# A change to a kernel

A Trainium2 kernel in raw Bass. Each change is traced through the code before it is run; then its result is given, and at the end why.

## The inputs

From the reference program:

~~~python
D_MODEL = 1024
BATCH = 1
SEQ = 256
DEPTH = 4
N_MIXERS = 3
N_A = (DEPTH + 2) // 3
N_B = (DEPTH + 1) // 3
N_C = DEPTH // 3
EPS = 1e-6
GM_CHUNK = 128
GM_GROUPS = 8
GM_INNER = 2 * D_MODEL
GM_GROUP_DIM = GM_INNER // GM_GROUPS
MLA_HEADS = 8
MLA_Q_RANK = D_MODEL // 4
MLA_KV_RANK = D_MODEL // 8
MLA_NOPE = 128
MLA_ROPE = 64
MLA_V = 128
ROPE_THETA = 10000.0
ATTN_BLOCK = 128
HG_HEADS = 8
HG_DK = 128
HG_DV = D_MODEL // HG_HEADS
HG_CHUNK = 64
FF_DIM = 2816
CONV_W = 3
DEPTH_2 = 2
D_MIX = D_MODEL
GROUP_DIM = 64
W_A = D_MIX // 4
W_SSD = D_MIX // 2
W_CONF = D_MIX - W_A - W_SSD
A_CONV = 3
SSD_HEAD_DIM = 64
SSD_HEADS = W_SSD // SSD_HEAD_DIM
SSD_GROUPS = 2
SSD_STATE = 128
SSD_CONV = 4
SSD_CHUNK = 128
SSD_XBC = W_SSD + 2 * SSD_GROUPS * SSD_STATE
CONF_KERNEL = 31
IN_COLS = 3 * W_A + W_SSD + SSD_XBC + SSD_HEADS + 2 * W_CONF
D_FF = ((8 * D_MODEL // 3 + 127) // 128) * 128
N_EXPERTS = 8
TOP_K = 2
D_FF_EXPERT = 7 * D_MODEL // 2
MOE_BLOCK = 128
EPS_2 = 1e-5
def setup_inputs(seed=0):
    out = dict(first_inputs(seed))
    for name, value in second_inputs(seed + 1).items():
        if name != "x":
            out[name + "_2"] = value
    return out
def setup_inputs(seed=0):
    import zlib
    import numpy as np
    out = dict(_drawn_inputs(seed))
    spreads = {}
    factors = {'conf_ln_g_2': 3.507,
     'conf_ln_b_2': 4.223,
     'norm_final_2': 8.125,
     'mla_q_norm_g': 3.006,
     'ssd_norm_w_2': 3.172,
     'norm_ffn_2': 2.934}
    for name, (base, spread) in spreads.items():
        noise = np.random.default_rng([zlib.crc32(name.encode()), seed]).standard_normal(out[name].shape)
        drawn = base * np.exp(spread * noise) if base else spread * noise
        out[name] = __import__('jax').numpy.asarray(drawn.astype(out[name].dtype))
    for name, factor in factors.items():
        out[name] = (out[name] * factor).astype(out[name].dtype)
    return out
~~~

## The kernel

This version passes the check below. Parts that the changes do not touch are left out, as marked.

~~~python
from contextlib import ExitStack
import concourse.bass as bass
from concourse import mybir
import numpy as np
F32 = mybir.dt.float32
I32 = mybir.dt.int32
ALU = mybir.AluOpType
ACT = mybir.ActivationFunctionType
AX_X = mybir.AxisListType.X
P = 128
TOK = 256
D = 1024
KD = D // P
# ... lines 14 to 17 left out
GM_INNER, GM_GROUPS = 2048, 8
KG = GM_INNER // P
HEADS = 8
Q_RANK, KV_RANK, NOPE, ROPE = 256, 128, 128, 64
# ... lines 22 to 39 left out
UP_CHUNKS = [(4, 512), (4, 512), (4, 512), (2, 256)]
UP_SLOTS, DOWN_SLOTS = 14, 7
# ... lines 42 to 51 left out
LEVELS = [128, 64, 32, 16, 8, 4, 2, 1]
NEG = -1e30
RING = 4
SLAB_TILES = 16
ADA_TILES = 6 * D // P
ADA_FIRST = 16
ADA_RING = 4
ADA_DEEP = 8
FIRST_PARTS = [(0, 2), (2, 4), (4, 6), (6, 7), (7, 8)]
SLABS = {
# ... lines 62 to 79 left out
class ExpertCounts:
    def __init__(self):
        self.slot, self.made, self.parts, self.bank_made, self.needs, self.number = {}, {}, {}, {}, {}, {}
        slot = made = parts = 0
        bank, held, n = {}, {}, 0
        for step in [None] + list(expert_order()) + ["end"]:
# ... lines 86 to 97 left out
            for kind, which in jobs:
                banks = {"gather": [6, 7][:(units_of(which) + 1) // 2], "flip": [6], "scatter": [7, 6, 7, 6]}[kind]
# ... lines 100 to 107 left out
    for kind, i in stages:
# ... lines 109 to 126 left out
def column_layout():
    at, n = {}, 0
# ... lines 129 to 137 left out
        at[name] = n
# ... lines 139 to 141 left out
CONST = {"ident": 0, "ones": P, "mean": 3 * P, "tri": 4 * P, "mask": 5 * P, "neg": 13 * P, "sel": 14 * P,
         "iota": 22 * P, "prior": 23 * P, "expert": 23 * P + 8, "base": 23 * P + 16,
         "nth": 23 * P + 16 + len(MORE), "fold": 23 * P + 16 + 2 * len(MORE),
         "first": 24 * P + 16 + 2 * len(MORE)}
# ... lines 146 to 149 left out
PAIR_PARTS = [(0, 4), (4, 8), (8, PAIRS)]
UP_SEVENS = {("sw_up", 0): range(3, KF), ("ff_up", DEPTH - 1): [m for m in range(3, 18) if m % 4 != 2]}
for layer in range(DEPTH - 1):
    UP_SEVENS["ff_up", layer] = (4, 7, 10, 13, 16)
# ... lines 154 to 161 stand in the diff
        self.seen = {}
        self.made = 0
    def tick(self):
        self.made += 1
        return self.sem
    def own(self, eng):
        eng.wait_ge(self.sem, self.made)
    def wait(self, eng, n=1):
        self.seen[eng] = self.seen.get(eng, 0) + n
        eng.wait_ge(self.sem, self.seen[eng])
# ... lines 172 to 175 left out
def build(nc, ins, out, stages=STAGES):
    order = program_order(stages)
    first_slab, n = {}, 0
    for sec in order:
        first_slab[sec] = n
        n += SLABS[sec[0]][0]
    with ExitStack() as ctx:
# ... lines 183 to 188 left out
        HT = sb("HT", [P, 2 * KD, TOK])
        H, T = HT[:, 0:KD, :], HT[:, KD:2 * KD, :]
        C = sb("C", [P, 4, 2, TOK])
        A = sb("A", [P, 32, TOK])
        B = sb("B", [P, 64, TOK])
        R = sb("R", [P, TOK])
        S = sb("S", [P, 2, TOK])
        dg = sb("dg", [P, 2, P])
        UW = sb("UW", [P, KD * (TOK + 4) + 2 * GM_GROUPS * P])
        U = UW[:, 0:KD * (TOK + 4)].rearrange("p (k t) -> p k t", k=KD)
        wsbs = UW[:, KD * (TOK + 4):KD * (TOK + 4) + 2 * GM_GROUPS * P]
# ... lines 200 to 213 left out
        ps = [ctx.enter_context(nc.psum_tensor(f"ps{i}", [P, 512], F32)) for i in range(8)]
# ... lines 215 to 217 left out
        ones = con[:, CONST["ones"]:CONST["ones"] + P]
# ... lines 219 to 239 left out
        slab_done = sem("slab_done")
        pe_done = Count(sem("pe_done"))
        free_act = sem("free_act")
# ... lines 243 to 247 left out
        dve_act = Count(sem("dve_act"))
        dve_pe = Count(sem("dve_pe"))
        h_ready = Count(sem("h_ready"))
# ... lines 251 to 284 left out
        put_together = Count(sem("put_together"))
# ... lines 286 to 339 left out
        hg_e = [B[:, 24 + 8 * n:32 + 8 * n, :] for n in range(3)]
# ... lines 341 to 350 left out
        v_tok = B[:, 0:16, :].rearrange("p (t a) c -> p t (a c)", t=2)
# ... lines 352 to 374 left out
        seven_s, up_s, (up_t,) = [[b.rearrange("p (n k c) -> p n k c", n=4, c=P) for b in bs] for bs in (
            (B[:, 54:62, :].rearrange("p a t -> p (a t)"), flat_c),
            (UW[:, 0:SLAB_TILES * P], UW[:, KD * (TOK + 4):KD * (TOK + 4) + SLAB_TILES * P]),
            (A[:, 22:30, :].rearrange("p a t -> p (a t)"),))]
# ... lines 379 to 381 left out
        gm_s = [b.rearrange("p (n k c) -> p n k c", n=4, c=P) for b in (B[:, 48:56, :].rearrange("p a t -> p (a t)"), flat_c)]
        H4 = H.rearrange("p (k j) (t c) -> p k j t c", j=2, t=2)
# ... lines 384 to 421 left out
        def bank_uses(name):
            n = SLABS[name][0]
            who = {"gm_in": "act", "mla_a": "act", "mla_qb": "act", "mla_kvb": "act", "hg_in": "act"}.get(name, "dve")
            banks = {"gm_out": 4, "ff_down": 3, "ff_last": 1, "sw_down": 3, "sw_last": 1, "mla_qb": 6}.get(name, n)
            return banks, who
        before, total = {}, dict(freed)
        for sec in order:
# ... lines 429 to 437 left out
            banks, who = bank_uses(sec[0])
# ... lines 439 to 442 left out
        def _(sp):
# ... lines 444 to 449 left out
            for k in range(KD):
                sp.dma_start(B[:, 8 * k:8 * k + 8, :].rearrange("p (q a) t -> p q (a t)", q=2), first_pairs[k])\
                  .then_inc(ada_first[k], 16)
                lo, hi = FIRST_PARTS[parts]
# ... lines 454 to 493 left out
            def slots(r, c, e):
                at = slots_before(r, c)
                first, count = (UP_SLOTS, DOWN_SLOTS) if c == "down" else (sum(n for n, _ in UP_CHUNKS[:c]), UP_CHUNKS[c][0])
# ... lines 497 to 536 left out
        def _(pool):
            pool.wait_ge(slab_done, RING)
            for q in range(ADA_LATE):
                if q >= ADA_RING:
                    pool.wait_ge(ada_used, ADA_FIRST + q - ADA_RING + 1)
                buf, ready, _ = ada_place(q)
                pool.dma_start(buf, ins["w_ada"][ADA_FIRST + q]).then_inc(ready, 16)
            for i in range(DEPTH - 1):
                pool.wait_ge(slab_done, first_slab[("ff_up", i)])
                pool.wait_ge(ada_used, (i + 1) * ADA_TILES)
                for n in range(ADA_TILES):
# ... lines 548 to 550 left out
                    buf, ready, _ = ada_place(q)
                    pool.dma_start(buf, ins["w_ada"][ADA_FIRST + q]).then_inc(ready, 16)
        @block.tensor
        def _(pe):
# ... lines 555 to 557 left out
            def banks_back(sec):
                pe.wait_ge(free_act, before[sec]["act"])
                pe.wait_ge(free_dve, before[sec]["dve"])
            def bank_wait(sec, m, r=0):
                _, who = bank_uses(sec[0])
                pe.wait_ge({"act": free_act, "dve": free_dve}[who], r + (before[sec][who] + m - 3))
            def pair(bank, slot, src, n=TOK):
                for j in range(2):
                    for k in range(KD):
                        last = mm(bank[:, j * n:(j + 1) * n], ring[:, slot, k * 256 + j * P:k * 256 + j * P + P],
                                  src[:, k, :], start=(k == 0), stop=(k == KD - 1))
                return last
# ... lines 570 to 577 left out
            def first_product(sec, shifted, sums):
# ... lines 579 to 581 left out
                for j in range(2):
                    bank = ps[5 * j]
# ... lines 584 to 596 left out
            def gemm(sec, slabs=None, behind=lambda: None):
                g0 = first_slab[sec]
                count = slabs or SLABS[sec[0]][0]
# ... lines 600 to 608 left out
                if rounds > 1:
                    with pe.Fori(0, rounds) as i:
                        for b in range(4):
                            slab_wait(g0 + s + b, i)
                            bank_wait(sec, s + b, i * 4)
                            pair(ps[b], (g0 + s + b) % RING, H).then_inc(slab_done, 1)
                    s += rounds * 4
                for t in range(s, count):
                    slab_wait(g0 + t)
                    bank_wait(sec, t)
                    pair(ps[t % 4], (g0 + t) % RING, H).then_inc(slab_done, 1)
            def gemm_deep(sec, src, kt, per_tile, tile_wait):
# ... lines 621 to 623 left out
                for m in range(4):
                    if m >= 2:
                        pe.wait_ge(free_dve, before[sec]["dve"] + m - 1)
                    for j in range(2):
                        bank = ps[7][:, 0:TOK] if m == 3 and j else ps[4 + m % 2][:, j * TOK:(j + 1) * TOK]
                        for part in range(per_tile):
                            g = g0 + s
                            slab_wait(g)
                            for k in range(per_slab):
                                kk = part * per_slab + k
                                if m == 0 and j == 0:
                                    tile_wait(kk)
                                last = mm(bank, ring[:, g % RING, k * P:(k + 1) * P], src[:, kk, :],
# ... lines 637 to 643 stand in the diff
                        (y, 0, w, 3, lambda k: summed(3, k)), (y, 2, sums, 0, lambda k: summed(0, k)),
                        (x, 3, sums, 1, lambda k: summed(1, k)), (y, 1, sums, 2, lambda k: summed(2, k)),
                        (x, 2, sums, 3, lambda k: values[:, k, 1, 1, :])]
                for n, (bank, at, stationary, kind, moving) in enumerate(jobs):
                    if n == 2 and wait_values:
                        values_summed.wait(pe)
# ... lines 650 to 656 stand in the diff
                g0 = first_slab[sec]
                for m in range(3):
                    pe.wait_ge(free_dve, before[sec]["dve"] + (m - 3))
                    for part, (lo, hi) in enumerate(PAIR_PARTS):
                        g = g0 + 3 * m + part
                        slab_wait(g)
                        if m == 0:
                            part_wait(lo, hi)
                        sevens(g, UP_PAIRS[m], seven_s[(3 * m + part) % 2], A4, lambda n, k: seven_t[:, n, k, :], lo, hi, PAIRS, m == 0)
            def gemm_up(sec):
                g0 = first_slab[sec]
                for t in range(1, KF):
                    g, bank = g0 + t, up_banks(t)[0]
# ... lines 670 to 673 left out
                    elif t == 1:
                        pair_as_made(ps[bank], g % RING).then_inc(slab_done, 1)
                    else:
                        pair(ps[bank], g % RING, H).then_inc(slab_done, 1)
# ... lines 678 to 689 left out
            def gemm_out(sec, src, tile_wait=None):
                g0 = first_slab[sec]
                for m in range(4):
# ... lines 693 to 695 left out
                    elif tile_wait is not None:
                        pe.wait_ge(free_act, before[sec]["act"] - 3 + m)
                    for j in range(2):
                        bank = ps[7][:, 0:TOK] if m == 3 and j else ps[m][:, j * TOK:(j + 1) * TOK]
# ... lines 700 to 711 left out
            def token_sums(col, tiles, wait=lambda n: None, bank=6):
# ... lines 713 to 729 left out
            def summed(bank=6):
                token_sums(0, [S[:, 0, :]], lambda n: sq_ready.wait(pe), bank).then_inc(stat_done.sem, 1)
            def norm(kind, i):
                _, shift, _, _, _ = norm_of(kind, i)
# ... lines 734 to 746 left out
            def two_norms():
                def sums():
                    token_sums(0, [S[:, 0, :]], lambda n: sq_ready.wait(pe))
                    token_sums(2, [S[:, 1, :]], lambda n: sq_ready.wait(pe)).then_inc(stat_done.sem, 1)
                first_product(("hy_in", 0), False, sums)
            def gmlp(i):
                j = i // 3
                sec, g0 = ("gm_in", j), first_slab[("gm_in", j)]
                if i == 0:
                    banks_back(sec)
                    for k in range(KD):
                        for n, (lo, _) in enumerate(FIRST_PARTS):
# ... lines 759 to 761 left out
                        for b in range(RING):
                            w = ring[:, b, k * 256:(k + 1) * 256]
                            for t in range(2):
                                a, v = (H[:, k, t * P:(t + 1) * P], w) if b else (w[:, t * P:(t + 1) * P], H[:, k, :])
                                last = mm(ps[b][:, t * TOK:(t + 1) * TOK], a, v, start=(k + t == 0),
                                          stop=(k == KD - 1 and t == 1))
                            if k == KD - 1:
                                last.then_inc(slab_done, 1)
                for m in range(1 if i else RING, GM_GROUPS + 1):
# ... lines 771 to 792 stand in the diff
                                act_pe.wait(pe)
                            if g >= 2:
                                sv_free.wait(pe)
                            for d in range(2):
                                for c in range(2):
                                    last = mm(ps[6 + g % 2][:, (2 * d + c) * P:(2 * d + c + 1) * P],
                                              v_tok[:, c, (2 * g + d) * P:(2 * g + d + 1) * P],
                                              ws_tok[:, c, g * P:(g + 1) * P], start=True, stop=True)
                            last.then_inc(pe_done.sem, 1)
# ... lines 802 to 809 left out
                for m in range(3):
                    for part, (lo, hi) in enumerate(GM_PARTS):
                        g = g0 + 2 * m + part
                        slab_wait(g)
                        if m == 0:
                            y_made.wait(pe, hi - lo)
# ... lines 816 to 824 left out
            def ffn(i):
                gemm_up(("ff_up", i))
                gemm_seven(("ff_down", i), lambda lo, hi: g_ready.wait(pe, 2 * (hi - lo)))
                gemm_last(("ff_last", i), A, before[("ff_down", i)]["dve"] + 1)
            def swiglu(_):
                gemm_up(("sw_up", 0))
                plain = UP_SEVENS["sw_up", 0][0]
                def part_wait(lo, hi):
                    if lo == 0:
                        pe.wait_ge(free_dve, before[("sw_up", 0)]["dve"] + plain)
                    g_ready.wait(pe, 2 * (hi - lo) - (0 if lo else plain))
                gemm_seven(("sw_down", 0), part_wait)
                gemm_last(("sw_last", 0), A, before[("sw_down", 0)]["dve"] + 1)
            def mla(i):
# ... lines 839 to 843 left out
                pe.wait_ge(free_act, before[("mla_a", 0)]["act"] + 1)
                for s in range(2):
                    g = first_slab[sec] + s
                    slab_wait(g)
                    for b in range(3):
# ... lines 849 to 855 left out
                        last.then_inc(slab_done if b == 2 else pe_done.sem, 1)
# ... lines 857 to 867 left out
                for b in range(4):
                    pe.wait_ge(free_act, before[("mla_qb", 0)]["act"] + 3 + b)
# ... lines 870 to 874 left out
                for b in range(4):
                    if b == 3:
                        pe.wait_ge(free_dve, before[sec]["dve"] + 1)
                    t, half = b // 2, b % 2
# ... lines 879 to 917 left out
            def hgrn(i):
# ... lines 919 to 925 left out
                def half(m, j):
# ... lines 927 to 985 left out
            def hybrid(i):
                sec, g0 = ("hy_in", i), first_slab[("hy_in", i)]
                a0, d0 = before[sec]["act"], before[sec]["dve"]
                def half(t, j):
# ... lines 990 to 1042 left out
                def outputs():
                    diff_made.skip(pe, 1)
                    dve_pe.wait(pe)
                    for q in range(4):
                        bank, c = ps[5 + 2 * (q // 2)], (q % 2) * TOK
# ... lines 1048 to 1086 left out
                for m in range(4):
# ... lines 1088 to 1090 left out
                    for j in range(2):
                        bank = ps[7][:, 0:TOK] if m == 3 and j else ps[m][:, j * TOK:(j + 1) * TOK]
# ... lines 1093 to 1103 left out
            def moe(_):
# ... lines 1105 to 1223 left out
                def down(r):
# ... lines 1225 to 1232 left out
                    for q in range(DOWN_SLOTS):
                        halves = loop and q == DOWN_SLOTS - 1
# ... lines 1235 to 1239 left out
                        for i in range(4):
# ... lines 1241 to 1245 left out
                            for u in range(nu):
                                for g in range(4):
                                    bank, col = (bank0 + u, 0) if loop else (bank0 + u // 2, (u % 2) * TOK)
# ... lines 1249 to 1278 left out
        def _(act):
            af = nc.scalar.activation
            ends = []
            def step(ins):
                ins.then_inc(act_step.tick(), 1)
                act_step.own(act)
            first = S[:, :, :].rearrange("p a t -> p (a t)")
            def evac(sec, func, dst):
                g0 = first_slab[sec]
                count = SLABS[sec[0]][0]
                y0_made.wait(act)
                af(dst(0), first, func).then_inc(free_act, 1)
                for t in range(1, min(4, count)):
                    act.wait_ge(slab_done, g0 + t + 1)
                    af(dst(t), ps[t][:, :], func).then_inc(free_act, 1)
# ... lines 1294 to 1296 left out
                if rounds > 1:
                    with act.Fori(0, rounds) as i:
                        for b in range(4):
                            act.wait_ge(slab_done, i * 4 + (g0 + b + 1))
                            af(dst(i * 4 + (b + 4)), ps[b][:, :], func).then_inc(free_act, 1)
                    s += rounds * 4
                g0 -= 4
                for t in range(s, count):
                    act.wait_ge(slab_done, g0 + t + 1)
                    af(dst(t), ps[t % 4][:, :], func).then_inc(free_act, 1)
# ... lines 1307 to 1310 left out
            def norm(kind, i):
                _, shift, _, _, _ = norm_of(kind, i)
# ... lines 1313 to 1338 left out
            def ada(_):
# ... lines 1340 to 1344 left out
            def gmlp(i):
                j = i // 3
                g0 = first_slab[("gm_in", j)]
                if i == 0:
                    act.wait_ge(slab_done, g0 + 1)
                else:
                    y0_made.wait(act)
# ... lines 1352 to 1365 stand in the diff
                root(small[:, 20:22], small[:, 18:20], GM_INNER).then_inc(act_done.tick(), 1)
                dve_act.wait(act)
                for c in range(2):
                    ins = af(ws_tok[:, c, :], wsbs[:, 0:GM_GROUPS * P], ACT.Identity, scale=small[:, 22 + c:23 + c])
                ins.then_inc(act_pe.tick(), 1)
                for m in range(2, GM_GROUPS):
                    gelu_u(m)
                pe_done.skip(act, 1 + GM_GROUPS)
            def ffn(i):
                sec = ("ff_up", i)
                g0 = first_slab[sec]
                f0 = before[sec]["dve"]
                for m in range(KF):
                    seven = m in UP_SEVENS[sec]
                    if seven:
                        put_together.wait(act)
# ... lines 1382 to 1388 left out
                    act.wait_ge(free_dve, f0 + m)
# ... lines 1390 to 1396 left out
                    else:
                        act.wait_ge(free_dve, f0 + m + 1)
# ... lines 1399 to 1403 left out
            def swiglu(_):
                g0 = first_slab[("sw_up", 0)]
                y0_made.wait(act)
                af(C[:, 0, 0, :], S[:, 0, :], ACT.Silu).then_inc(silu_done.sem, 1)
                for m in range(1, KF):
                    if m in UP_SEVENS["sw_up", 0]:
                        put_together.wait(act)
# ... lines 1411 to 1415 left out
            def mla(_):
# ... lines 1417 to 1425 left out
                ins.then_inc(free_act, 1)
# ... lines 1427 to 1430 left out
                halves_swapped(A[:, 4, :], ps[1][:, TOK:512]).then_inc(free_act, 1)
                g = first_slab[("mla_qb", 0)]
                for m in range(6):
                    if m % 3 == 2:
                        act.wait_ge(slab_done, g + m // 3 + 1)
                    else:
                        pe_done.wait(act)
# ... lines 1438 to 1442 left out
                    ins.then_inc(free_act, 1)
# ... lines 1444 to 1450 left out
                for b in range(4):
# ... lines 1452 to 1455 left out
                    af(B[:, 32 + 2 * b:34 + 2 * b, :].rearrange("p a t -> p (a t)"), [ps[4], ps[5], ps[7], ps[6]][b][:, :],
                       ACT.Identity, scale=small[:, 26 + b // 2:27 + b // 2]).then_inc(free_act, 1)
# ... lines 1458 to 1476 left out
            def hgrn(_):
# ... lines 1478 to 1487 left out
                def two(k):
                    return A[:, k:k + 2, :].rearrange("p a t -> p (a t)")
# ... lines 1490 to 1500 left out
                def take(n):
# ... lines 1502 to 1506 left out
                    else:
                        L = LEVELS[n]
# ... lines 1509 to 1609 left out
            def moe(_):
# ... lines 1611 to 1627 left out
                def rows(r):
                    nu, loop = units_of(r), not isinstance(r, int)
                    bank0, at = (4, 0) if loop else (y_bank[r], batch_at(r))
# ... lines 1631 to 1658 left out
        def _(dve):
            tt, ts, stt = nc.vector.tensor_tensor, nc.vector.tensor_scalar, nc.vector.scalar_tensor_tensor
            def step(ins):
                ins.then_inc(dve_step.tick(), 1)
                dve_step.own(dve)
# ... lines 1664 to 1671 left out
            def gather_squares(k, n, half=0, to=T):
                for t in range(k, k + n):
                    if t == 0:
                        continue
                    first = to[:, 0, :] if t == 1 else S[:, half, :]
# ... lines 1677 to 1684 left out
            def u_tiles(nxt, k, n):
                for t in range(k, k + n):
                    if nxt[0] == "final_1":
                        col = V("norm_mix_2", t)
                    else:
                        _, shift, gain, _, _ = norm_of(*nxt)
# ... lines 1691 to 1693 left out
            def next_columns(nxt):
                _, shift, gain, scale, _ = norm_of(*nxt)
# ... lines 1696 to 1699 left out
            def sums_of_values(a, t):
                tt(t[:, 0], a[:, :, 0, 1, :], a[:, :, 0, 0, :], ALU.subtract)
                step(tt(t[:, 2], a[:, :, 1, 1, :], a[:, :, 0, 1, :], ALU.subtract))
                step(tt(t[:, 1], a[:, :, 1, 1, :], t[:, 0], ALU.subtract))
                tt(t[:, 3], a[:, :, 1, 0, :], t[:, 1], ALU.subtract).then_inc(values_summed.tick(), 1)
            def value_sums(part, made):
                lo, hi = PAIR_PARTS[part]
                made(2 * hi)
                sums_of_values(A4[:, lo:hi], seven_t[:, :, lo:hi, :])
            def sums_of_weights(g, sums, n):
                dve.wait_ge(w_ready[g % RING], 16 * (g // RING))
                w, sums = seven_w(g)[:, :, 0:n, :], sums[:, :, 0:n, :]
                tt(sums[:, 2], w[:, 0], w[:, 2], ALU.subtract)
                step(tt(sums[:, 0], w[:, 2], w[:, 3], ALU.add))
                step(tt(sums[:, 1], sums[:, 0], w[:, 0], ALU.subtract))
                tt(sums[:, 3], w[:, 1], sums[:, 1], ALU.subtract).then_inc(weights_summed.tick(), 1)
            def gm_weight_sums(j, n):
# ... lines 1717 to 1719 left out
                sums_of_weights(g, gm_s[n % 2], 4)
            def weight_sums(sec, n):
                lo, hi = PAIR_PARTS[n % 3]
                g = first_slab[sec] + n
                if n > 1:
                    dve.wait_ge(slab_done, g - 1)
                sums_of_weights(g, seven_s[n % 2], hi - lo)
            def up_weight_sums(sec, m):
                if m in UP_SEVENS[sec]:
                    g = first_slab[sec] + m
                    dve.wait_ge(slab_done, g - 1)
                    sums_of_weights(g, up_s[m % 2], KD // 2)
            def up_value_sums(sec, m):
# ... lines 1733 to 1758 stand in the diff
                g0 = first_slab[sec]
                ends = [g0 + per_bank * (m + 1) for m in range(4)]
                half_end = g0 + 3 * per_bank + per_bank // 2
                if seven == sec:
                    pairs = GM_PAIRS
                elif seven:
                    g1 = first_slab[seven]
                    ends, half_end = [g0 + 3, g0 + 6, g0 + 9, g1 + 4], g1 + 2
                def add(m, k, n, bank):
                    if gated:
                        for j in range(n):
                            ins = stt(out=X[:, k + j, :], in0=bank[:, j * TOK:(j + 1) * TOK],
# ... lines 1771 to 1777 left out
                for m in range(3):
                    between(m)
                    dve.wait_ge(slab_done, ends[m])
                    bank = ps[m] if per_bank == 1 else ps[4 + m % 2]
                    add(m, 2 * m, 2, seven_out(m, pairs) if seven else bank).then_inc(free_dve, 1)
                    dve.wait_ge(free_dve, before[sec]["dve"] + m + 1)
# ... lines 1784 to 1808 left out
                add(3, 7, 1, ps[3] if seven else ps[7]).then_inc(free_dve, 1)
                dve.wait_ge(free_dve, before[sec]["dve"] + 4)
# ... lines 1811 to 1814 left out
                if gain is not None:
                    step(times_gain(7, 1, gain))
                    step(tt(T[:, 6, :], X[:, 7, :], X[:, 7, :], ALU.mult))
                    tt(S[:, 1, :], S[:, 1, :], T[:, 6, :], ALU.add).then_inc(sq_ready.tick(), 1)
                if ahead and nxt[0] != "moe":
                    u_tiles(nxt, 7, 1)
            def first_values(sec, shifted):
                step(nc.vector.tensor_copy(R[:, :], ps[6][:, TOK:512]))
                dve.wait_ge(slab_done, first_slab[sec] + 1)
# ... lines 1824 to 1862 left out
            def two_norms():
# ... lines 1864 to 1874 left out
                for k in range(KD):
                    tt(H[:, k, :], U[:, k, 0:TOK], ps[6][:, TOK:512], ALU.mult).then_inc(h_ready.sem, 1)
# ... lines 1877 to 1880 left out
            def ada_next(n):
                buf, ready, count = ada_place(n - ADA_FIRST)
                dve.wait_ge(ready, count)
                ada_tile(buf, n).then_inc(ada_used, 1)
            def ada_bias(lo, hi):
                dve.wait_ge(ada_used, hi)
                step(tt(mod[:, lo:hi], mod[:, lo:hi], V("ada_b", lo, hi - lo), ALU.add))
            def ada(_):
# ... lines 1889 to 1896 left out
                for k in range(KD):
# ... lines 1898 to 1901 left out
                    if k == 0:
                        stat_done.skip(dve, 1)
                        root_done.wait(dve)
                        step(nc.vector.reciprocal(small[:, 24:26], small[:, 24:26]))
# ... lines 1906 to 1911 stand in the diff
                ws = wsbs[:, 0:GM_GROUPS * P].rearrange("p (g t) -> p g t", g=GM_GROUPS)
                if i == 0:
                    for n in range(ADA_FIRST, ADA_FIRST + 4):
                        ada_next(n)
                dve.wait_ge(spatial_ready, 16 * (j + 1))
                tt(ws, ws, tri.rearrange("p (o t) -> p o t", o=1).to_broadcast([P, GM_GROUPS, P]), ALU.mult)\
                    .then_inc(dve_pe.tick(), 1)
                if i == 0:
# ... lines 1920 to 1925 stand in the diff
                step(ts(small[:, 16:18], small[:, 16:18], 1.0 / GM_INNER, None, ALU.mult))
                for t in range(2):
                    ins = ts(v_tok[:, t, :], v_tok[:, t, :], small[:, 16 + t:17 + t], None, ALU.subtract)
                step(ins)
                for t in range(2):
                    ins = stt(out=T[:, :, :].rearrange("p a t -> p (a t)"), in0=v_tok[:, t, :], scalar=1.0,
                              in1=v_tok[:, t, :], op0=ALU.mult, op1=ALU.mult, accum_out=small[:, 18 + t:19 + t])
# ... lines 1933 to 1935 left out
                pe_done.wait(dve)
                for g in range(GM_GROUPS):
# ... lines 1938 to 1949 left out
                for q in range(4):
                    for g in range(2 * q, 2 * q + 2):
                        pe_done.wait(dve)
# ... lines 1953 to 1959 left out
                    for m in range(2 * q, 2 * q + 2):
                        dve.wait_ge(free_act, f0 + GM_GROUPS + m + 1)
# ... lines 1962 to 1999 left out
            def ffn(i):
                sec = ("ff_up", i)
                def taps(m):
                    seven = m in UP_SEVENS[sec]
# ... lines 2004 to 2047 left out
                def between(m):
                    sums = ((1, 2, 3, 4), (5, 6, 7), (8,), ())[m]
# ... lines 2050 to 2061 left out
            def swiglu(_):
# ... lines 2063 to 2071 left out
                def made(n):
                    dve.wait_ge(free_dve, before[("sw_up", 0)]["dve"] + plain)
# ... lines 2074 to 2090 left out
            def mla(_):
                s, c = B[:, 60, :], B[:, 61, :]
                tt(B[:, 0:2, :], S[:, :, :], S[:, :, :], ALU.mult).then_inc(latent_squared.tick(), 1)
                act_done.wait(dve)
                a0 = before[("mla_a", 0)]["act"]
                dve.wait_ge(free_act, a0 + 2)
                tt(B[:, 3, :], A[:, 3, :], c, ALU.mult)
                step(tt(B[:, 4, :], A[:, 4, :], s, ALU.mult))
                for n in range(2):
                    lo, hi = 64 * n, 64 * n + 64
# ... lines 2101 to 2108 left out
                dve.wait_ge(free_act, q0 + 2)
# ... lines 2110 to 2142 left out
            def hgrn(_):
# ... lines 2144 to 2151 left out
                step(nc.vector.reciprocal(lbs[:, 4, :], lbs[:, 4, :]))
                step(tt(lbs[:, 5, :], lbs[:, 1, :], lbs[:, 2, :], ALU.add))
                step(tt(lbs[:, 0, :], lbs[:, 5, :], lbs[:, 4, :], ALU.mult))
                step(ts(lbs[:, 1, :], lbs[:, 0, :], -1.0, 1.0, ALU.mult, ALU.add))
# ... lines 2156 to 2162 stand in the diff
                        sums_of_weights(g0 + m + 2, up_s[m % 2], KD // 2)
                for m in range(4):
                    dve.wait_ge(free_act, f0 + m + 1)
                    for k in range(2 * m, 2 * m + 2):
                        ins = ts(B[:, 8 + k, :], A[:, 8 + k, :], lbs[:, 1, k:k + 1], lbs[:, 0, k:k + 1],
                                 ALU.mult, ALU.add)
                    if m == 1:
                        sums_of_values(H4, up_t)
                    if m in (1, 2):
                        sums_of_weights(g0 + m + 3, up_s[(m + 3) % 2], KD // 2)
# ... lines 2173 to 2176 left out
                for k in range(KD):
                    ins = nc.vector.tensor_tensor_scan(B[:, 16 + k, :], ones_wide, B[:, 8 + k, :], 0.0,
                                                       ALU.mult, ALU.add)
                step(ins)
# ... lines 2181 to 2201 stand in the diff
                    m = con[:, o:o + P].bitcast(I32).rearrange("p (o q c) -> p o q c", o=1, q=1)\
                        .to_broadcast([P, 2, 2, P])
                    for b in range(4):
                        ins = nc.vector.copy_predicated(att[:, 2 * b:2 * b + 2, 0:3:2, :], m,
# ... lines 2206 to 2213 left out
                for n in range(len(LEVELS)):
# ... lines 2215 to 2225 left out
                for b in range(4):
                    hg_squared.wait(dve)
                    nc.vector.tensor_copy(B[:, 2 * b:2 * b + 2, :].rearrange("p a t -> p (a t)"), ps[4 + b][:, :])\
                        .then_inc(dve_pe.tick(), 1)
# ... lines 2230 to 2239 left out
                dve.wait_ge(free_act, f0 + 15)
# ... lines 2241 to 2245 left out
                dve.wait_ge(free_act, f0 + 16)
# ... lines 2247 to 2395 left out
            def moe(_):
                lg, eq, one, two, l2, gt = [rt[:, n, :, :] for n in range(6)]
# ... lines 2398 to 2497 left out
                count = con[:, CONST["nth"]:CONST["nth"] + nm]
# ... lines 2499 to 2511 left out
                def put_gates(b):
                    dst, at = gplace[flip_of[b]], 0
# ... lines 2514 to 2519 left out
                def mult(r, c):
                    nu, half, loop = units_of(r), UP_CHUNKS[c][1] // 2, not isinstance(r, int)
# ... lines 2522 to 2543 left out
                def add(at):
                    dve.wait_ge(side_taken, at)
                    for m in range(4):
                        dve.wait_ge(side_done, at + (m + 1))
# ... lines 2548 to 2593 left out
            for b in range(CREDIT):
                nc.vector.memset(small[:, 48 + b:49 + b], 0.0).then_inc(free_act, 1)
# ... lines 2596 to 2601 left out
def pairs(w):
    n = w.shape[1] // 256
    return w.reshape(KD, P, n, 256).transpose(2, 1, 0, 3).reshape(n, P, KD * 256)
# ... lines 2605 to 2610 left out
def sevened(slabs, which):
    slabs = slabs.copy()
    for m in which:
        slabs[m] = slabs[m].reshape(P, KD // 2, 2, 2, P).transpose(0, 3, 2, 1, 4).reshape(P, SLAB_TILES * P)
    return slabs
def in_sevens(w):
    parts = []
    for m in range(3):
        pairs_ = w[:, 256 * m:256 * m + 256].reshape(PAIRS, 2, P, 2, P).transpose(3, 1, 2, 0, 4).reshape(4, P, PAIRS, P)
        for lo, hi in PAIR_PARTS:
            slab = np.zeros((4, P, 4, P), np.float32)
            slab[:, :, :hi - lo] = pairs_[:, :, lo:hi]
# ... lines 2623 to 2627 left out
def lay_out(v):
    f = {k: np.asarray(a) for k, a in v.items()}
    def zeros(*shape):
        return np.zeros(shape, np.float32)
# ... lines 2632 to 2639 stand in the diff
    r1, r2 = w[:, 384:416], w[:, 416:448]
    a["w_mla_a"] = pairs(np.concatenate([w[:, :384], r1, r2, r1, r2], 1))
    w = f["mla_w_qb"][0].reshape(Q_RANK, HEADS, NOPE + ROPE)
    r1, r2 = w[:, :, 128:160], w[:, :, 160:192]
    w = np.concatenate([np.concatenate([r1, r2], 2).reshape(Q_RANK, 4, P), w[:, :, :128]], 1)
# ... lines 2645 to 2647 left out
    a["w_mla_o"] = pairs(f["mla_w_o"][0])
    w = f["hg_w_in"][0]
    a["w_hg_in"] = sevened(pairs(np.concatenate([w[:, 1024:2048], w[:, :1024], w[:, 2048:]], 1)), range(4, 8))
    a["w_hg_o"] = pairs(f["hg_w_o"][0])
# ... lines 2652 to 2681 left out
    half = ROPE // 2
# ... lines 2683 to 2739 left out
    ins = {k: nc.dram_tensor(k, x.shape, _mybir.dt.from_np(x.dtype), kind="ExternalInput").ap()
           for k, x in arrays.items()}
# ... lines 2742 to 2746 left out
~~~

## The check

Each version is built for the chip and then run in the instruction-level simulator with its race detector on. The run must end, and the outputs must be finite and agree with the reference within bounds. A version can fail by a data race, a semaphore race, a deadlock, NaN or inf, wrong values, a read of memory that it has not written, or a refusal by the build. The simulator fills memory that was never written with NaN and refuses most reads of bytes that still belong to an earlier tile.

## Change 1, to the kernel above

~~~diff
--- before.py
+++ after.py
@@ -154,8 +154,11 @@
 UP_PAIRS = [(2, 3), (4, 7), (5, 6), (0, 1)]
 GM_PAIRS = [(4, 5), (6, 7), (0, 1)]
 GM_PARTS = [(0, 4), (4, 8)]
+GM_SEVENS = range(3, GM_GROUPS + 1)
 def up_banks(m):
     return UP_PAIRS[(m - 2) % 4] if m > 1 else (m, None)
+def gm_banks(j, m):
+    return up_banks(m) if j and m <= GM_GROUPS else ((m - 1) % 4, None) if j else (m % 4, None)
 class Count:
     def __init__(self, sem):
         self.sem = sem
@@ -637,7 +640,7 @@
                                           start=(kk == 0), stop=(kk == kt - 1))
                             last.then_inc(slab_done, 1)
                             s += 1
-            def sevens(g, banks, sums, values, summed, lo, hi, count, wait_values):
+            def sevens(g, banks, sums, values, summed, lo, hi, count, wait_values, by_token=False):
                 x, y = ps[banks[0]], ps[banks[1]]
                 w = seven_w(g)
                 jobs = [(x, 0, w, 0, lambda k: values[:, k, 0, 0, :]), (x, 1, w, 1, lambda k: values[:, k, 1, 0, :]),
@@ -650,7 +653,8 @@
                     elif n == 3:
                         weights_summed.wait(pe)
                     for k in range(lo, hi):
-                        last = mm(bank[:, at * P:(at + 1) * P], stationary[:, kind, k - lo, :], moving(k),
+                        a, b = stationary[:, kind, k - lo, :], moving(k)
+                        last = mm(bank[:, at * P:(at + 1) * P], b if by_token else a, a if by_token else b,
                                   start=(n in (0, 2) and k == 0), stop=(n in (6, 5) and k == count - 1))
                 last.then_inc(slab_done, 1)
             def gemm_seven(sec, part_wait):
@@ -771,22 +775,32 @@
                     slab = flat_c if (i, m) == (0, RING) else ring[:, (g0 + m) % RING, :]
                     slab_wait(g0 + m)
                     bank_wait(sec, m)
+                    if j and m in GM_SEVENS:
+                        sevens(g0 + m, gm_banks(j, m), gm_s[m % 2], H4, lambda n, k: up_t[:, n, k, :], 0, KD // 2, KD // 2,
+                               m == GM_SEVENS[0], True)
+                        continue
                     for t in range(2):
                         for k in range(KD):
                             if i and m == 1 and t == 0:
                                 h_ready.wait(pe)
-                            last = mm(ps[m % 4][:, t * TOK:(t + 1) * TOK], H[:, k, t * P:(t + 1) * P],
+                            last = mm(ps[gm_banks(j, m)[0]][:, t * TOK:(t + 1) * TOK], H[:, k, t * P:(t + 1) * P],
                                       slab[:, k * 256:(k + 1) * 256],
                                       start=(k == 0), stop=(k == KD - 1))
                     last.then_inc(slab_done, 1)
-                dve_pe.wait(pe)
-                for half in range(2):
-                    last = mm(ps[4 + half][:, :], ones, wsbs[:, half * 512:half * 512 + 512], start=True, stop=True)
-                last.then_inc(pe_done.sem, 1)
+                def weight_columns():
+                    dve_pe.wait(pe)
+                    for half in range(2):
+                        last = mm(ps[4 + half][:, :], ones, wsbs[:, half * 512:half * 512 + 512], start=True, stop=True)
+                    last.then_inc(pe_done.sem, 1)
+                if i == 0:
+                    weight_columns()
                 for m in range(GM_GROUPS + 1, 2 * GM_GROUPS):
                     slab_wait(g0 + m)
                     bank_wait(sec, m)
-                    pair(ps[m % 4], (g0 + m) % RING, H).then_inc(slab_done, 1)
+                    pair(ps[gm_banks(j, m)[0]], (g0 + m) % RING, H).then_inc(slab_done, 1)
+                    if i and m == GM_GROUPS + 2:
+                        pe.wait_ge(free_act, before[sec]["act"] + GM_GROUPS + 1)
+                        weight_columns()
                     if 3 <= m - GM_GROUPS < 7:
                         for g in range(2 * (m - GM_GROUPS - 3), 2 * (m - GM_GROUPS - 3) + 2):
                             if g == 0:
@@ -1352,14 +1366,20 @@
                 af(A[:, 0:2, :].rearrange("p a t -> p (a t)"), ps[0][:, :] if i == 0 else first, ACT.Gelu_apprx_tanh)\
                     .then_inc(free_act, 1)
                 for m in range(GM_GROUPS):
-                    act.wait_ge(slab_done, g0 + m + 2)
+                    seven = j and m + 1 in GM_SEVENS
+                    if seven:
+                        put_together.wait(act)
+                    else:
+                        act.wait_ge(slab_done, g0 + m + 2)
                     for t in range(2):
-                        ins = af(v_tok[:, t, m * TOK:(m + 1) * TOK], ps[(m + 1) % 4][:, t * TOK:(t + 1) * TOK],
+                        v = v_tok[:, t, m * TOK:(m + 1) * TOK]
+                        ins = af(v, v if seven else ps[gm_banks(j, m + 1)[0]][:, t * TOK:(t + 1) * TOK],
                                  ACT.Gelu_apprx_tanh, accum_out=small[:, t * 8 + m:t * 8 + m + 1])
                     ins.then_inc(free_act, 1)
                 def gelu_u(m):
                     act.wait_ge(slab_done, g0 + GM_GROUPS + m + 1)
-                    af(A[:, 2 * m:2 * m + 2, :].rearrange("p a t -> p (a t)"), ps[m % 4][:, :], ACT.Gelu_apprx_tanh)\
+                    af(A[:, 2 * m:2 * m + 2, :].rearrange("p a t -> p (a t)"), ps[gm_banks(j, GM_GROUPS + m)[0]][:, :],
+                       ACT.Gelu_apprx_tanh)\
                         .then_inc(free_act, 1)
                 gelu_u(1)
                 dve_act.wait(act)
@@ -1733,26 +1753,26 @@
                 if m == 1 and UP_SEVENS[sec]:
                     dve.wait_ge(slab_done, first_slab[sec] + 2)
                     sums_of_values(H4, up_t)
+            def halves(ap):
+                return ap.rearrange("p (o t) -> p o t", o=2)
             def together(banks, first, second, scratch):
                 x, y = ps[banks[0]], ps[banks[1]]
                 one, u, uu = scratch[:, 0:P], scratch[:, P:TOK], scratch[:, TOK:2 * TOK]
                 def two(ap):
                     return ap.rearrange("p (o t) -> p o t", o=1).to_broadcast([P, 2, P])
-                def halves(ap):
-                    return ap.rearrange("p (o t) -> p o t", o=2)
                 step(nc.vector.tensor_copy(one, x[:, 0:P]))
-                tt(first[:, 0:P], one, x[:, P:2 * P], ALU.add)
+                tt(first[:, 0, :], one, x[:, P:2 * P], ALU.add)
                 step(tt(u, one, x[:, 3 * P:4 * P], ALU.add))
                 step(tt(halves(uu), two(u), halves(y[:, P:3 * P]), ALU.add))
-                tt(first[:, P:2 * P], uu[:, P:2 * P], x[:, 2 * P:3 * P], ALU.add)
-                return tt(halves(second), two(uu[:, 0:P]), halves(y[:, 0:4 * P])[:, :, 0:P], ALU.add)
+                tt(first[:, 1, :], uu[:, P:2 * P], x[:, 2 * P:3 * P], ALU.add)
+                return tt(second, two(uu[:, 0:P]), halves(y[:, 0:4 * P])[:, :, 0:P], ALU.add)
             def seven_out(m, pairs=UP_PAIRS):
                 o = H[:, 2:4, :].rearrange("p a t -> p (a t)")
-                step(together(pairs[m], o[:, 0:TOK], o[:, TOK:2 * TOK], H[:, 0:2, :].rearrange("p a t -> p (a t)")))
+                step(together(pairs[m], halves(o[:, 0:TOK]), halves(o[:, TOK:2 * TOK]), H[:, 0:2, :].rearrange("p a t -> p (a t)")))
                 return o
             def up_together(sec, m, first, second):
                 dve.wait_ge(slab_done, first_slab[sec] + m + 1)
-                together(up_banks(m), first, second, S[:, :, :].rearrange("p a t -> p (a t)")).then_inc(put_together.tick(), 1)
+                together(up_banks(m), halves(first), halves(second), S[:, :, :].rearrange("p a t -> p (a t)")).then_inc(put_together.tick(), 1)
                 put_together.own(dve)
                 nc.vector.memset(small[:, 44:45], 0.0).then_inc(free_dve, 1)
             def residual(sec, per_bank, gated, nxt, between=lambda m: None, gain=None, seven=None, pairs=UP_PAIRS):
@@ -1906,6 +1926,20 @@
                         diagonals(dg[:, :, :], 2, small[:, 24:26]).then_inc(diag_made.tick(), 1)
                         spread_done.wait(dve)
                     tt(T[:, k, :], X[:, k, :], ps[6][:, TOK:512], ALU.mult).then_inc(dve_act.tick(), 1)
+            def value_slabs(j):
+                g0, f0, first = first_slab["gm_in", j], before["gm_in", j]["act"], GM_SEVENS[0]
+                sums_of_values(H4, up_t)
+                sums_of_weights(g0 + first, gm_s[first % 2], KD // 2)
+                sums_of_weights(g0 + first + 1, gm_s[(first + 1) % 2], KD // 2)
+                dve.wait_ge(free_act, f0 + 1)
+                for m in GM_SEVENS:
+                    dve.wait_ge(slab_done, g0 + m + 1)
+                    v = v_tok[:, :, (m - 1) * TOK:m * TOK]
+                    together(gm_banks(j, m), v[:, :, 0:P], v[:, :, P:TOK], S[:, :, :].rearrange("p a t -> p (a t)"))\
+                        .then_inc(put_together.tick(), 1)
+                    put_together.own(dve)
+                    if m + 2 in GM_SEVENS:
+                        sums_of_weights(g0 + m + 2, gm_s[m % 2], KD // 2)
             def gmlp(i):
                 j = i // 3
                 f0 = before[("gm_in", j)]["act"]
@@ -1920,6 +1954,8 @@
                     for n in range(ADA_FIRST + 4, ADA_FIRST + 8):
                         ada_next(n)
                     dve.wait_ge(vec_rest, 16)
+                else:
+                    value_slabs(j)
                 dve.wait_ge(free_act, f0 + GM_GROUPS + 1)
                 step(nc.vector.tensor_reduce(small[:, 16:18], small[:, 0:16].rearrange("p (t m) -> p t m", t=2),
                                              AX_X, ALU.add))
@@ -2156,7 +2192,7 @@
                 f0, g0 = before[("hg_in", 0)]["act"], first_slab[("hg_in", 0)]
                 def query(m):
                     dve.wait_ge(slab_done, g0 + m + 1)
-                    together((m % 4, m), A[:, 2 * m - 8, :], A[:, 2 * m - 7, :], S[:, :, :].rearrange("p a t -> p (a t)"))\
+                    together((m % 4, m), halves(A[:, 2 * m - 8, :]), halves(A[:, 2 * m - 7, :]), S[:, :, :].rearrange("p a t -> p (a t)"))\
                         .then_inc(put_together.tick(), 1)
                     put_together.own(dve)
                     if m < 6:
@@ -2181,21 +2217,21 @@
                 bc = B[:, 16:24, :].rearrange("p a c -> p (a c)")
                 kc = B[:, 0:8, :].rearrange("p a c -> p (a c)")
                 qc = A[:, 0:8, :].rearrange("p a c -> p (a c)")
-                def halves(ap, L):
+                def level_halves(ap, L):
                     v = ap.rearrange("p (g l) -> p g l", l=2 * L)
                     return v[:, :, 0:L], v[:, :, L:2 * L], v[:, :, L - 1:L].to_broadcast([P, 8 * TOK // (2 * L), L])
                 def differences(n):
-                    left, right, mid = halves(bc, LEVELS[n])
-                    to_left, to_right, _ = halves(hg_e[n % 3].rearrange("p a c -> p (a c)"), LEVELS[n])
+                    left, right, mid = level_halves(bc, LEVELS[n])
+                    to_left, to_right, _ = level_halves(hg_e[n % 3].rearrange("p a c -> p (a c)"), LEVELS[n])
                     if n >= 3:
                         dve.wait_ge(att_free, n - 1)
                     tt(to_left, mid, left, ALU.subtract)
                     tt(to_right, right, mid, ALU.subtract).then_inc(dve_act.tick(), 1)
                 def decayed(n):
-                    left, right, _ = halves(hg_e[n % 3].rearrange("p a c -> p (a c)"), LEVELS[n])
+                    left, right, _ = level_halves(hg_e[n % 3].rearrange("p a c -> p (a c)"), LEVELS[n])
                     act_done.wait(dve)
-                    tt(left, left, halves(kc, LEVELS[n])[0], ALU.mult)
-                    tt(right, right, halves(qc, LEVELS[n])[1], ALU.mult).then_inc(dve_pe.tick(), 1)
+                    tt(left, left, level_halves(kc, LEVELS[n])[0], ALU.mult)
+                    tt(right, right, level_halves(qc, LEVELS[n])[1], ALU.mult).then_inc(dve_pe.tick(), 1)
                 def take(n):
                     pe_done.wait(dve)
                     o = CONST["mask"] + (n - 1) * P if n >= 0 else CONST["mask"] + 7 * P
@@ -2632,8 +2668,8 @@
     a = {}
     a["w_ada"] = f["ada_w"].transpose(0, 2, 1).reshape(DEPTH * ADA_TILES, P, D)
     a["c_rows"] = np.broadcast_to(f["c"].reshape(1, D), (P, D))
-    a["w_gm_in"] = np.concatenate([pairs(np.concatenate([w[:, :256], w[:, GM_INNER:], w[:, 256:GM_INNER]], 1))
-                                   for w in f["gm_w_in"]])
+    first, second = [pairs(np.concatenate([w[:, :256], w[:, GM_INNER:], w[:, 256:GM_INNER]], 1)) for w in f["gm_w_in"]]
+    a["w_gm_in"] = np.concatenate([first, sevened(second, GM_SEVENS)])
     w = f["gm_w_out"]
     a["w_gm_out"] = np.concatenate([deep(w[0], 16), gm_sevens(w[1]), deep(w[1], 16)[6:]])
     w = f["mla_w_a"][0]
~~~

### Trace

1. The diff, hunk by hunk.
- `GM_SEVENS = range(3, 9)` and `gm_banks(j, m)` are new.
- `sevens` gains `by_token`, which swaps the two matmul operands.
- PE gmlp, j=1: slabs 3..8 go through `sevens`, using `gm_s`, `up_t` and bank pairs. The `ones` product becomes `weight_columns`, issued after slab 10 for i=3, into ps[4] and ps[5].
- ACT gmlp: slabs 3..8 wait for `put_together` and apply gelu in place in `v_tok`. Bank numbers come from `gm_banks`.
- DVE: `halves` moves outward, and `together` takes `[P,2,P]` destinations.
- DVE: `value_slabs` is new and is called for j=1.
- hgrn: `query` wraps its destinations, and the level helper is renamed.
- Host: slabs 3..8 of the second `w_gm_in` are sevened.

2. Banks for j=0. `gm_banks(0, m)` is `m % 4`. ACT's old `(m + 1) % 4` and old `m % 4` for slab 8+m both agree with it, so layer 0 is unchanged. `weight_columns()` also stays in its old place for i=0.

3. Banks for j=1. Slab 1 uses bank 1, 2 uses 2, 3 uses (4,7), 4 uses (5,6), 5 uses (0,1), 6 uses (2,3), 7 uses (4,7), 8 uses (5,6). Slabs 9..15 use 0,1,2,3,0,1,2. `bank_wait` waits for `free_act >= f0+m-3`, and ACT reaches f0+m+1 once slab m is taken (m up to 8).
- Slab 5 waits f0+2, so slab 1 has left bank 1.
- Slab 6 waits f0+3, so slab 2 has left bank 2.
- Slab 7 waits f0+4 (slab 3), and slab 8 waits f0+5 (slab 4).
- Slab 9 waits f0+6 (slab 5), and slab 10 waits f0+7.
- Slab 11 waits f0+8, and slab 6 needed f0+7. Slab 12 waits f0+9.
- Slab 13 reuses bank 0 from slab 9. `gelu_u(1)` is increment 10, and the wait is f0+10.
- Slabs 14 and 15 wait f0+11 and f0+12, matching slabs 10 and 11.

DVE's bank reads come before `put_together`, on which ACT waits before its `free_act` increment. They are covered too.

4. Do the first bank pairs meet an older reader? Slab 4 takes ps[5] and ps[6], which the first product and the norm used. Its wait is f0+1, and ACT increments that after `y0_made`, the signal that DVE has formed the first slab. Slab 3 uses ps[4] and ps[7]. Slab 1 has already waited for `h_ready`, so the previous residual's reads are behind it.

5. `weight_columns` writes ps[4] and ps[5], last used by slabs 7 and 8. The line `pe.wait_ge(free_act, before[sec]["act"] + GM_GROUPS + 1)` is f0+9, which is slab 8's gelu. The spatial products on ps[6] and ps[7] begin at m=11, after it. Its `pe_done` increment still precedes theirs, so DVE's count keeps its meaning. Is there a cycle? f0+9 needs the sixth `put_together`, which needs slab 8 done; PE issued slab 8 earlier. There is no cycle.

6. Semaphore totals. `value_slabs` ticks `weights_summed` for slabs 3 and 4, then for 5,6,7,8 at m=3,4,5,6. That is six, against six PE waits. `values_summed` ticks once, and PE waits once at m=3. `put_together` ticks six times, and ACT waits at m+1=3..8, also six. DVE's `slab_done >= g0+m+1` is slab m finished.

7. Weight-sum buffers. Slab 3 uses `gm_s[1]` (flat_c), and slab 4 uses `gm_s[0]` (B tiles 48..55). Slab 5 is formed in `gm_s[1]` after DVE has seen slab 3 done, and slab 8 in `gm_s[0]` after slab 6. PE reads `gm_s[m % 2]`, the same parity. `v_tok` is B tiles 0..15 and gelu of u uses A tiles 0..15, while `up_t` is A tiles 22..29, so none overlap. The ring slab is held until PE finishes, and PE waits for `weights_summed` before the summed jobs.

8. Orientation. Previously a block was weight^T × values, with rows as columns of W. Swapping gives rows as tokens. `first` holds weight column block 0 for t=0,1 and `second` holds block 1. `v[:, :, 0:P]` and `v[:, :, P:TOK]` are `[P,2,128]` with exactly that placement. The host reshape `(KD//2, 2, 2, P)` transposed gives kind 2c+j, and `H4` splits tiles as 2k+j, so the pairing agrees. Each `start` still clears the bank on its first job only.

9. Scratch S. It holds slab 0's product for ACT. `dve.wait_ge(free_act, f0 + 1)` precedes the first `together`. Later rounds follow `put_together.own(dve)`. Each PSUM operation has one PSUM input, as the Trainium skill's PSUM page requires, because `one` and `uu` are in SBUF.

10. Is H complete when `sums_of_values(H4, up_t)` reads it on DVE? The Trainium skill's VectorE page says the pipeline DRAIN does not make a same-engine read-after-write safe. `value_slabs` has no own wait in front. The ffn form waits on `slab_done` first, and hgrn sits behind `free_act` f0+2. Here only the spatial DMA wait and the `ws` product lie between. The lines that write H and order its end are left out. A later DVE `step` there would close it; the printed lines neither close nor prove this.

11. DVE waits for `spatial_ready` before `value_slabs`, and PE slab 3 now depends on DVE. If that DMA were queued behind slab 7's load there would be a cycle. Its issuing line is left out, so nothing printed shows this.

12. `together`'s other callers are `seven_out`, `up_together` and `query`. All now pass `halves(...)` of 256-wide rows. Inside hgrn the local helper is renamed, so `query` reaches the outer one. The printed level callers are all renamed. `first, second` unpack the N_A = 2 weights.

13. Bank reuse, counts, orientation and buffer parity all close. The riskiest new access is DVE's early read of H, whose ordering rests on unprinted lines; among printed accesses it is bank 4/5 reuse, closed by the f0+9 wait. The forecast is a pass, with a data race on H as the main alternative.

Verdict before the run: it passes the check (chance of passing: 66 in 100).

### Result

The version failed with a data race.

~~~text
RaceCondition: Single-core race (core 0)
READ(HT) without proper synchronization with prior op WRITE(HT) which is Activation instruction #415, but this READ is only synchronized with Activation instructions through #414.
Prior Instruction I-16073 : ACT Activation wait:S[dve_act]>=63 out=[dt.float32@HT_set:[[4096, 128], [1, 256]]] in=[dt.float32@HT_set+2048:[[4096, 128], [1, 256]], dt.float32@mod_set+144:[[192, 128], [1, 1]], 1, 0] func=ActivationFunctionType.Identity  update:S[h_ready]++1
Current Instruction I-19367 : DVE TensorTensor out=[dt.float32@A_set+5632:[[8192, 128], [1, 512]]] in=[dt.float32@HT_set+128:[[4096, 128], [512, 4], [1, 128]], dt.float32@HT_set:[[4096, 128], [512, 4], [1, 128]]] op=AluOpType.subtract 
~~~

## Trying a fix

Step 10 found this fault. The DVE read of `HT`, I-19367, is the first subtract of `sums_of_values(H4, up_t)`. DVE is ordered through Activation #414 only, while #415, I-16073, writes H tile 0 and increments `h_ready`. A wait for slab 1 covers it.

~~~diff
--- before.py
+++ after.py
@@ -1929,4 +1929,5 @@
             def value_slabs(j):
                 g0, f0, first = first_slab["gm_in", j], before["gm_in", j]["act"], GM_SEVENS[0]
+                dve.wait_ge(slab_done, g0 + 2)
                 sums_of_values(H4, up_t)
                 sums_of_weights(g0 + first, gm_s[first % 2], KD // 2)
~~~

PE takes `h_ready` for every k in slab 1, so `slab_done` at `g0 + 2` puts all eight H writes before the DVE read, as `up_value_sums` does. Slabs 0 and 1 need nothing from `value_slabs`, so no cycle arises, and no count changes. The wait also covers PE's earlier reads of the scratch buffers. The remaining risk is a second fault in bank or buffer use on left-out lines. Chance of passing: 80 in 100.

The patched version passed the check.

The run confirms that slab 1's completion orders the read of H and that no hidden second fault showed; the patched version was not run on a chip. The patch cures the fault. Its wait stands before both `sums_of_weights` calls too, which read no H, so they can no longer run before slab 1 ends. The forecast's words on earlier readers of the scratch buffers rest partly on left-out lines, a guess.

## Why change 1 failed

The rule is that a new reader on another engine must be ordered behind the last write, by a wait that its own engine passes at or before the read. Before the change no printed DVE line of the gmlp path read H ahead of the gelus; PE was the reader, and `h_ready.wait(pe)` for every k protected it.

A chip could be harmed too. The Trainium skill's architecture page says that engines run in parallel, ordered only by semaphores, and that unsynchronised access to the same memory is a real hazard. DVE could sum stale H.

The trace in hindsight. Step 10 asked the right question about `sums_of_values(H4, up_t)`, but treated H as a same-engine DVE product and looked for a later DVE `step` to close it. It then let the verdict lean on that possibility, and step 13 ranked the race as only an alternative. The writer's engine was assumed.

The printed code already pointed to the missing order. PE's `h_ready.wait(pe)` stands inside slab 1's loop, so H may still be in the making when slab 1 starts. Step 10 noted that the ffn form waits on `slab_done` before the same call, and did not count the contrast as evidence. The `spatial_ready` wait before `value_slabs` covers only a DMA.

Step 11's possible cycle is not borne out: the patched version keeps the same `spatial_ready` wait and the same dependence of PE on DVE, and its run ended. The bank and count steps (3, 5, 6) recount correctly.

To carry over. When a change lets another engine read a buffer that its usual consumer takes tile by tile on a ready semaphore, find a wait on the new reader's engine, at or before the read, that can pass only after the last of those increments; a sibling call of the same helper shows which wait it needs.
